# A change to a kernel

A Trainium2 kernel in Tile for eight cores. Each change is traced through the code before it is run; then its result is given, and at the end why.

## The inputs

From the reference program:

~~~python
D_MODEL = 2048
BATCH = 1
SEQ = 256
DEPTH = 1
PLE_DIM = 256
CHUNK = 128
SGU_GROUPS = 8
SGU_GROUP_DIM = 128
SGU_WIDTH = SGU_GROUPS * SGU_GROUP_DIM
SB_HEADS = 8
SB_HEAD_DIM = 128
SB_WIDTH = SB_HEADS * SB_HEAD_DIM
Q_BLOCK = 128
FFN_HIDDEN = ((8 * D_MODEL + 3 * 256 - 1) // (3 * 256)) * 256
EPS = 1e-6
IN_COLS = 2 * SGU_WIDTH + 3 * SB_WIDTH + 2 * D_MODEL
N_MEM = 256
D_MIX = D_MODEL
D_CONV = 3 * D_MIX // 8
D_POOL = 3 * D_MIX // 8
D_XATT = D_MIX // 4
CONV_HEAD_DIM = 128
CONV_HEADS = D_CONV // CONV_HEAD_DIM
CONV_WIDTH = 3
POOL_WINDOWS = (2, 4, 8, 16)
POOL_GROUPS = len(POOL_WINDOWS)
POOL_GROUP_DIM = D_POOL // POOL_GROUPS
XATT_HEADS = 4
XATT_HEAD_DIM = D_XATT // XATT_HEADS
D_FF = ((8 * D_MODEL // 3 + 255) // 256) * 256
FFN_CONV_WIDTH = 3
D_IN = 3 * D_CONV + D_POOL + D_XATT
_drawn_inputs = setup_float32
def setup_float32(seed=0):
    out = dict(first_inputs(seed))
    for name, value in second_inputs(seed + 1).items():
        if name != "x":
            out[name + "_2"] = value
    return out
def setup_float32(seed=0):
    import zlib
    import numpy as np
    out = dict(_drawn_inputs(seed))
    spreads = {}
    factors = {'sgu_norm_g': 4.246,
     'q_norm_g': 6.023,
     'k_norm_g': 6.213,
     'ple_norm_g': 6.022,
     'g_mem_2': 8.0,
     'pool_scale_2': 8.798,
     'ffn_conv_b_2': 26.861,
     'g_ffn_2': 5.13}
    for name, (base, spread) in spreads.items():
        noise = np.random.default_rng([zlib.crc32(name.encode()), seed]).standard_normal(out[name].shape)
        drawn = base * np.exp(spread * noise) if base else spread * noise
        out[name] = __import__('jax').numpy.asarray(drawn.astype(out[name].dtype))
    for name, factor in factors.items():
        out[name] = (out[name] * factor).astype(out[name].dtype)
    return out
def setup_inputs():
    return {k: jnp.asarray(v).astype(jnp.bfloat16) for k, v in setup_float32(0).items()}
~~~

## The kernel

This version passes the check below. Parts that the changes do not touch are left out, as marked.

~~~python
from concourse import mybir
import concourse.bass as bass
import numpy as np
import ml_dtypes
AF = mybir.ActivationFunctionType
ALU = mybir.AluOpType
AX = mybir.AxisListType
BF = mybir.dt.bfloat16
F32 = mybir.dt.float32
CORES = ("core_a", "core_b", "hbm")
EPS = 1e-6
# ... lines 12 to 20 stand in the diff
    return {
        "sgu_norm_g": (None, c, None),
        "w_s": (None, c, None, None),
# ... lines 24 to 49 left out
def kernel(tc, ins, outs):
    nc = tc.nc
# ... lines 52 to 63 stand in the diff
        pp = es.enter_context(tc.psum_pool(name="ps", bufs=1))
        def sb(shape, dt=BF, name=None, tag=None, bufs=None):
            kw = {}
            for sh, n, names in SHARED:
                if name in names:
                    tag, bufs = sh, n
            if tag:
                kw["tag"] = tag
            if bufs:
                kw["bufs"] = bufs
            return pool.tile(shape, dt, name=name, **kw)
        def mmps(shape, dt=F32, name="mm"):
            return pp.tile(shape, dt, name=name, tag="mm", bufs=4)
        def tpps(shape, dt=F32, name="tp"):
            return pp.tile(shape, dt, name=name, tag="tp", bufs=2)
# ... lines 79 to 124 stand in the diff
        wg = R0[:, 10240:10240 + 8192].rearrange("p (k n) -> p k n", k=16)
        win = ins["w_in"][0].rearrange("(k p) n -> p k n", p=128)
        for k0 in range(0, 16, 4):
# ... lines 128 to 130 left out
        for k0 in range(0, 16, 8):
            wdma(wu[:, k0:k0 + 8, :], win[:, k0:k0 + 8, bass.ds(pid * 128, 128)])
        for k0 in range(0, 16, 8):
# ... lines 134 to 136 left out
        xc = sb([128, 2, 256], name="xc")
# ... lines 138 to 141 left out
        for t, nm in enumerate(("w_up_a", "w_up_b")):
            wdma(wab[:, t], ins[nm][0].rearrange("(k p) n -> p k n", p=128))
        for k0 in range(0, 16, 8):
            wdma(wo[:, k0:k0 + 8], ins["w_o"][0].rearrange("(k p) n -> p k n", p=128)[:, k0:k0 + 8])
        def load_ffn_in(w, src):
# ... lines 147 to 155 stand in the diff
                wdma(w[:, k0], r[:, k0])
            wdma(w[0:64, 5], src[640:704])
# ... lines 158 to 241 stand in the diff
            return sb([128, 2, 8], F32, name=name)
        class Ex:
            def __init__(self, name, stat):
# ... lines 245 to 247 left out
                self.cm = tc.collective(replica_groups=groups, shared_outs=outs_,
                                        sems=4 if stat else 2, stream="s" + name)
            def __enter__(self):
                self.cc = self.cm.__enter__()
                return self
            def __exit__(self, *a):
                return self.cm.__exit__(*a)
            def send(self, h, tile):
                cc = self.cc
                inc = cc.remote_dma_broadcast_einops(self.g[:, h], tile, remote_sem=cc.sems[h],
                                                     repeat="R p f -> S p R f")
                cc.wait_inc(cc.sems[h], inc, acquire=[self.g[:, h]])
            def send_stat(self, h, tile):
                cc = self.cc
                inc = cc.remote_dma_broadcast_einops(self.st[:, h], tile, remote_sem=cc.sems[2 + h],
                                                     repeat="R p -> S p R" if len(tile.shape) == 1 else "R p f -> S p (R f)")
                cc.wait_inc(cc.sems[2 + h], inc, acquire=[self.st[:, h]])
        def send_x(ex, h, xf, gcols):
            xg = sb([128, 2, T], name="xg", tag="xg", bufs=2)
            for j in range(2):
                V.tensor_scalar(xg[:, j, :], xf[:, j, :], pc[:, gcols + j:gcols + j + 1], None, op0=ALU.mult)
            ex.send(h, xg[:].rearrange("p a t -> p (a t)"))
            sq = sb([128, 2, T], name="sq", tag="sq", bufs=2)
            S.activation(sq[:], xf[:], AF.Square)
            sp = smps([128, 1])
            for j in range(2):
                P.matmul(sp[:], sq[:, j, :], ones_b[:], start=(j == 0), stop=(j == 1))
            ssb = sb([128, 1], F32, name="ssb", tag="ssb", bufs=2)
            V.tensor_copy(ssb[:], sp[:])
            ex.send_stat(h, ssb[:])
        def rstd_of(ex, h, bc=True):
            tot = sb([128, 1], F32, name="tot", tag="tot", bufs=2)
            V.tensor_reduce(tot[:], ex.st[:, h, :], axis=AX.X, op=ALU.add)
            rc = sb([128, 1], F32, name="rc", tag="rc", bufs=4)
# ... lines 282 to 296 stand in the diff
        tg = []
        with ex1:
            Y = [None, None]
            gv = [None, None]
            uT = [None, None]
            for h in range(2):
                hs = slice(h * T, (h + 1) * T)
                ps = mmps([128, 512])
                for k in range(16):
                    P.matmul(ps[:], hT[:, k, hs], wq[:, k, :], start=(k == 0), stop=(k == 15))
                ss = sb([128, 2], F32, name="ssqk", tag="ssqk", bufs=2)
                jk = sb([128, 2, 128], name="jk", tag="jk", bufs=2)
# ... lines 309 to 317 stand in the diff
                rv = sb([128, 1], F32, name="rv", tag="rv", bufs=2)
                rms_pow(rv[:], ssv[:], 128, 1)
# ... lines 320 to 326 stand in the diff
                for j in range(2):
                    P.transpose(tq[:, j, :], qn[:, j, :], identf[:])
                qT = sb([128, T], F32, name="qT", tag="qT", bufs=2)
                S.copy(qT[:], tq[:, 0, :])
                V.tensor_scalar(kTs[:, hs], tq[:, 1, :], gqk[:], None, op0=ALU.mult)
# ... lines 332 to 344 stand in the diff
                P.matmul(z[:, 0:nk], qT[:], kTs[:, 0:nk], start=True, stop=True)
                th = sb([128, 256], F32, name="th", tag="th", bufs=2)
                S.activation(th[:, 0:nk], z[:, 0:nk], AF.Tanh, scale=0.5)
                V.tensor_scalar(th[:, 0:nk], th[:, 0:nk], 0.5, 0.5, op0=ALU.mult, op1=ALU.add)
                V.tensor_tensor(th[:, nk - 128:nk], th[:, nk - 128:nk], strict[:], op=ALU.mult)
                om = sb([128, 256], F32, name="om", tag="om", bufs=2)
# ... lines 351 to 353 left out
                V.tensor_tensor_scan(pr[:, 0:nk][:, ::-1], om[:, 0:nk][:, ::-1], om[:, 0:nk][:, ::-1], 1.0,
                                     op0=ALU.mult, op1=ALU.bypass)
                wt = sb([128, 256], name="wt", tag="wt", bufs=2)
# ... lines 357 to 363 stand in the diff
                for j in range(h + 1):
                    P.matmul(py[:], va[:, j, :], wT[:, j, :], start=(j == 0), stop=(j == h))
                S.copy(y[:, 1, :], py[:])
                Y[h] = y
            for h in range(2):
                hs = slice(h * T, (h + 1) * T)
                pg = mmps([128, 4, T])
                for j in range(4):
# ... lines 372 to 379 stand in the diff
        ex2 = Ex("m", False)
        with ex2:
            for h in range(2):
                yg = ex1.g[:, h].rearrange("p r (a t) -> p r a t", a=2)
                ps = mmps([128, 4, T])
                for a in range(2):
                    for j in range(2):
# ... lines 387 to 393 stand in the diff
                ex2.send(h, mg[:].rearrange("p a t -> p (a t)"))
        def kr(ex, h):
            return ex.g[:, h].rearrange("p r (a t) -> p (r a) t", a=2)
        ex3 = Ex("x1", True)
        x1 = []
        with ex3:
            for h in range(2):
                g = kr(ex2, h)
                ps = mmps([128, 2, T])
                for j in range(2):
                    for k in range(16):
                        P.matmul(ps[:, j, :], wo[:, k, j * 128:(j + 1) * 128], g[:, k, :],
                                 start=(k == 0), stop=(k == 15))
# ... lines 407 to 413 stand in the diff
        def hid_cols(w, k, kind, i):
            o = {"g": 0, "m": 640, "u": 768}[kind] + i * 128
# ... lines 416 to 425 left out
        for h in range(2):
# ... lines 427 to 444 stand in the diff
                        S.activation(sg[:], ev[:], AF.Silu)
                else:
                    b0 = 0 if gi == 1 else 3
# ... lines 448 to 456 left out
        for k0 in range(0, 16, 8):
            wdma(wpg[:, k0:k0 + 8], ins["w_ple_gate"][0].rearrange("(k p) n -> p k n", p=128)[:, k0:k0 + 8])
        wdma(wpl[:], ins["w_ple"][0].rearrange("(k p) n -> p k n", p=128))
        pt_ = sb([128, 2, 256], name="pt_")
        wdma(pt_[:], ins["p"][0, 0].rearrange("(h p) n -> p h n", p=128))
        i2 = ins["w_in_2"][0].rearrange("(k p) n -> p k n", p=128)
        for k0 in range(0, 16, 8):
# ... lines 464 to 466 left out
        mem = sb([128, 2, 2048], name="mem", tag="xm")
# ... lines 468 to 472 left out
        o2 = ins["w_out_2"][0]
        wdma(wo2[0:96, :, 0, :], o2[0:768].rearrange("(r p) n -> p r n", p=96))
# ... lines 475 to 482 stand in the diff
        R0b = sb([128, 22528], name="R0b", tag="R0")
        wup = R0b[:].rearrange("p (k n) -> p k n", k=16)
# ... lines 485 to 504 stand in the diff
                    c0 = (q * 4 + b) * 128
# ... lines 506 to 509 left out
                if q % 2 == 0:
                    S.copy(flat[:, q * 4:q * 4 + 4, :], ps[:])
# ... lines 512 to 522 stand in the diff
        for j in range(2):
# ... lines 524 to 526 left out
        ex5 = Ex("x2", True)
        x2 = []
# ... lines 529 to 546 stand in the diff
        for h in range(2):
# ... lines 548 to 550 left out
        pwT = sb([96, 2, 8, 96], name="pwT", tag="xm")
# ... lines 552 to 561 stand in the diff
                for dh in range(2):
                    P.matmul(ps[:, i, :], pwT[:, dh, 2 * g4 + i, :], wpr[0:96, 2 * g4 + dh, :],
                             start=(dh == 0), stop=(dh == 1))
            S.copy(wo2[0:96, 2 * g4:2 * g4 + 2, 1, :], ps[:])
        ex6 = Ex("x3", True)
        x3 = []
        with ex6:
            for h in range(2):
# ... lines 570 to 576 left out
                t0 = sb([128, 2, T], F32, name="t0", tag="t0", bufs=2)
                V.tensor_tensor(t0[:], ps[:], bc3(rb[:], 2), op=ALU.mult)
                S.activation(t0[:], t0[:], AF.Tanh, scale=0.5)
                V.scalar_tensor_tensor(t0[:], t0[:], 1.0, pleh[:, :, h * T:(h + 1) * T], op0=ALU.add, op1=ALU.mult)
# ... lines 581 to 588 stand in the diff
        with ex7:
            for h in range(2):
                g = kr(ex6, h)
                rc, rb = rstd_of(ex6, h)
# ... lines 593 to 599 stand in the diff
                    P.matmul(pspv[:], g[:, k, :], wi2[:, k, 288:384], start=(k == 0), stop=(k == 15))
                V.tensor_scalar(pvn[h][:], pspv[:], rc[:], None, op0=ALU.mult)
# ... lines 602 to 609 left out
                ee = sb([128, 256], F32, name="ee", tag="ee", bufs=2)
# ... lines 611 to 614 left out
                pb = sb([128, 256], name="pb", tag="pb", bufs=2)
# ... lines 616 to 622 stand in the diff
                pa = smps([128, 2, T])
# ... lines 624 to 628 left out
                psc = mmps([96, 3, T])
                for j in (1, 2, 0):
# ... lines 631 to 644 stand in the diff
                if h:
                    P.matmul(pl[:], pvn[0][:], band[:, 2, :], start=False, stop=True)
                S.copy(M[0:96, 1, :], pl[:])
                ex7.send(h, M[:].rearrange("p a t -> p (a t)"))
        ex8 = Ex("x4", True)
        x4t = []
        wo2f = wo2.rearrange("p r a n -> p (r a) n")
        with ex8:
            for h in range(2):
                g = kr(ex7, h)
                ps = mmps([128, 2, T])
                for j in range(2):
                    for k in range(16):
                        P.matmul(ps[:, j, :], wo2f[:, k, j * 128:(j + 1) * 128], g[:, k, :],
# ... lines 659 to 665 stand in the diff
                xt4 = sb([128, 256], F32, name=f"xt4{h}")
                S.copy(xt4[:], tp[:].rearrange("p a t -> p (a t)"))
                x4t.append(xt4)
        yb = sb([128, 11, 2 + 256], name="yb")
# ... lines 670 to 674 left out
        for h in range(2):
            g = kr(ex8, h)
            rc, rb = rstd_of(ex8, h)
            act = sb([128, 6, T], name="act", tag="act", bufs=2)
            o = 2 + h * T
            sg = None
            for gi, blocks in enumerate(GROUPS):
# ... lines 682 to 688 stand in the diff
                V.tensor_tensor(yb[:, b0:b0 + nb, o:o + T], ps[:, 0:nb, :], bc3(rb[:], nb), op=ALU.mult)
                if gi == 2:
                    V.tensor_tensor(yb[:, 10, o:o + T], ps[:, 2, :], rb[:], op=ALU.mult)
# ... lines 692 to 708 stand in the diff
                        S.activation(sg[:], c[:], AF.Silu)
                else:
                    a0 = 0 if gi == 1 else 3
# ... lines 712 to 717 stand in the diff
                for k in range(6):
# ... lines 719 to 735 stand in the diff
                jf = sb([128, 256], name="jf", tag="jf", bufs=2)
# ... lines 737 to 739 left out
        for h in range(2):
            rc, _ = rstd_of(exf, h, bc=False)
            ob = sb([128, 2048], name=f"ob{h}", tag=("xm", "hT")[h])
            V.tensor_scalar(ob[:], exf.g[:, h].rearrange("p r f -> p (r f)"), rc[:], None, op0=ALU.mult)
            nc.sync.dma_start(out=out[0, h * 128:(h + 1) * 128, :], in_=ob[:])
~~~

## The check

Each version is built for the chip and then run in the instruction-level simulator with its race detector on. The run must end, and the outputs must be finite and agree with the reference within bounds. A version can fail by a data race, a semaphore race, a deadlock, NaN or inf, wrong values, a read of memory that it has not written, or a refusal by the build. The simulator fills memory that was never written with NaN and refuses most reads of bytes that still belong to an earlier tile. Tile gives a tile its slot at its first write; tiles of one tag take their slots in the order in which the code first writes them, while other ready work may be reordered; a deadlock over slots is found when the kernel is built. The race detector takes semaphore waits and drains, with what follows from them, as order. Queue order serves between TensorE's matmuls and transposes, except in the row-tile case below; on another engine it does not order a compute instruction's write after an earlier compute instruction's read, whatever the distance. It also counts as data races, when nothing orders them, two engines on one PSUM bank and 32-partition quadrant, reads included; two matmuls from different row tiles of one tiling mode into one bank and quadrant; and two Pool instructions in which different Q7 cores both read or both write the same 16 partitions, the cores being counted from each operand's start partition. A wait on an engine's compute instruction covers its earlier compute instructions. Most reads of SBUF or PSUM bytes last written under another tensor's name are refused, padding included.

## Change 1, to the kernel above

~~~diff
--- before.py
+++ after.py
@@ -12,9 +12,9 @@
 T = 128
 HID = 704
 SHARED = (
-    ("f1", 6, ('xc', 'th', 'om', 'ee', 't0', 'x5', 'm4', 'qn')),
-    ("f2", 6, ('ev', 'cc', 'c1', 'c0', 'sg', 'zc')),
-    ("h5", 10, ('wt', 'wT', 'sq', 'qT', 'pb', 'pbT', 'mg', 'jk', 'jf', 'gvt', 'fo', 'dg', 'cv', 'Y', 'M', 'xg')),
+    ("f1", 6, ('pt_', 'pT', 'xc', 'th', 'om', 'ee', 't0', 'x5', 'm4', 'qn')),
+    ("f2", 5, ('plwa', 'plwb', 'ev', 'cc', 'c1', 'c0', 'sg', 'zc')),
+    ("h5", 11, ('ym', 'ut', 'us', 'qb', 'um', 'wt', 'wT', 'sq', 'qT', 'pb', 'pbT', 'mg', 'jk', 'jf', 'gvt', 'fo', 'dg', 'cv', 'Y', 'M', 'xg')),
 )
 def input_shard_spec():
     c = CORES
@@ -52,12 +52,10 @@
     out = outs[0]
     V, S, G, P = nc.vector, nc.scalar, nc.gpsimd, nc.tensor
     groups = [list(range(8))]
-    identb_d = nc.inline_tensor(np.eye(128).astype(ml_dtypes.bfloat16), name="identb")
-    identf_d = nc.inline_tensor(np.eye(128, dtype=np.float32), name="identf")
+    ii = np.arange(128)
+    consts = np.concatenate([np.eye(128), ii[:, None] <= ii[None, :], ii[None, :] < ii[:, None]], 1)
+    consts_d = nc.inline_tensor(consts.astype(ml_dtypes.bfloat16), name="consts")
     bands_d = nc.inline_tensor(_bands().astype(ml_dtypes.bfloat16), name="bands")
-    ii = np.arange(128)
-    strict_d = nc.inline_tensor((ii[None, :] < ii[:, None]).astype(np.float32), name="strict")
-    upper_d = nc.inline_tensor((ii[:, None] <= ii[None, :]).astype(ml_dtypes.bfloat16), name="upper")
     from contextlib import ExitStack
     with ExitStack() as es:
         pool = es.enter_context(tc.sbuf_pool(name="sb", bufs=1))
@@ -79,46 +77,66 @@
         def smps(shape, dt=F32, name="sm"):
             return pp.tile(shape, dt, name=name, tag="sm", bufs=2)
         stream = []
-        DEPTH = 4
+        AHEAD_NS = 3300
         def wdma(o, i):
             d = nc.sync.dma_start(out=o, in_=i)
-            if len(stream) >= DEPTH:
-                tc.add_manual_dep(
-                    d.ins, stream[-DEPTH].ins.name,
-                    mybir.DependencyInfo(mybir.DependencyClass.Sync, mybir.DependencyReason.DATA),
-                    reason="bounded weight stream",
-                )
-            stream.append(d)
+            n = 1
+            for v in o.shape:
+                n *= v
+            run = i.shape[-1] * 2
+            ns = n * 2 / 330.0 * (2 if run < 512 else 1)
+            ahead = ns
+            for prev, pns in reversed(stream):
+                if ahead > AHEAD_NS:
+                    tc.add_manual_dep(
+                        d.ins, prev.ins.name,
+                        mybir.DependencyInfo(mybir.DependencyClass.Sync, mybir.DependencyReason.DATA),
+                        reason="bounded weight stream",
+                    )
+                    break
+                ahead += pns
+            stream.append((d, ns))
             return d
+        x_d = ins["x"][0]
+        cst = sb([128, 384], name="cst")
+        nc.sync.dma_start(out=cst[:], in_=consts_d[:])
+        identb, upper = cst[:, 0:128], cst[:, 128:256]
+        arow = sb([16, 128], name="arow")
+        nc.scalar.dma_start(out=arow[:], in_=ins["attn_norm_g"][0].rearrange("(k p) -> k p", p=128))
+        xt = sb([128, 2, 2048], name="xt", tag="xm")
+        for h in range(2):
+            wdma(xt[:, h, :], x_d[h * 128:(h + 1) * 128, :])
         pid = nc.sync.partition_id()
-        x_d = ins["x"][0]
-        xt = sb([128, 2, 2048], name="xt", tag="xm")
-        for h in range(2):
-            wdma(xt[:, h, :], x_d[h * 128:(h + 1) * 128, :])
-        identb = sb([128, 128], name="identb_s")
-        S.dma_start(out=identb[:], in_=identb_d[:])
-        prow = sb([128, 128], name="prow")
-        V.memset(prow[:], 0.0)
-        def prow_dma(eng, r0, n, src):
-            return eng.dma_start(out=prow[r0:r0 + n, 0:src.shape[-1]], in_=src)
-        prow_dma(S, 0, 16, ins["attn_norm_g"][0].rearrange("(k p) -> k p", p=128))
-        identf = sb([128, 128], F32, name="identf_s")
-        S.dma_start(out=identf[:], in_=identf_d[:])
-        prow_dma(S, 40, 1, ins["q_norm_g"][:, :])
-        prow_dma(S, 41, 1, ins["k_norm_g"][:, :])
-        prow_dma(S, 42, 1, ins["sgu_norm_g"][0])
-        prow_dma(S, 32, 2, ins["ffn_norm_g"][0].rearrange("(k p) -> k p", p=128))
-        prow_dma(S, 34, 2, ins["ple_norm_g"][0].rearrange("(k p) -> k p", p=128))
-        prow_dma(S, 36, 2, ins["g_mix_2"][0].rearrange("(k p) -> k p", p=128))
-        prow_dma(S, 38, 2, ins["g_ffn_2"][0].rearrange("(k p) -> k p", p=128))
-        strict = sb([128, 128], F32, name="strict_s")
-        S.dma_start(out=strict[:], in_=strict_d[:])
-        upper = sb([128, 128], name="upper_s")
-        S.dma_start(out=upper[:], in_=upper_d[:])
+        gpid = nc.gpsimd.partition_id()
+        prowA = sb([32, 128], name="prowA")
+        V.memset(prowA[:], 0.0)
+        prowB = sb([80, 128], name="prowB")
+        V.memset(prowB[:], 0.0)
+        def prow_dma(tile, r0, n, src):
+            return G.dma_start(out=tile[r0:r0 + n, 0:src.shape[-1]], in_=src)
+        prow_dma(prowA, 8, 1, ins["q_norm_g"][:, :])
+        prow_dma(prowA, 9, 1, ins["k_norm_g"][:, :])
+        prow_dma(prowA, 10, 1, ins["sgu_norm_g"][0])
         ws_raw = sb([128, 128], name="ws_raw")
-        S.dma_start(out=ws_raw[:], in_=ins["w_s"][0, 0])
+        G.dma_start(out=ws_raw[:], in_=ins["w_s"][0, 0])
         bs_bc = sb([128, 128], name="bs_bc")
-        S.dma_start(out=bs_bc[:], in_=ins["b_s"][0, 0:1, :].to_broadcast([128, 128]))
+        G.dma_start(out=bs_bc[:], in_=ins["b_s"][0, 0:1, :].to_broadcast([128, 128]))
+        for i, nm in enumerate(("ffn_norm_g", "ple_norm_g", "g_mix_2", "g_ffn_2")):
+            prow_dma(prowA, 2 * i, 2, ins[nm][0].rearrange("(k p) -> k p", p=128))
+        prow_dma(prowB, 0, 16, ins["g_mem_2"][0].rearrange("(k p) -> k p", p=128))
+        prow_dma(prowB, 16, 3, ins["conv_w_2"][0])
+        prow_dma(prowB, 19, 8, ins["pool_scale_2"][0].rearrange("(k p) -> k p", p=96))
+        for j in range(4):
+            src = ins["ffn_conv_w_2"][0, j] if j < 3 else ins["ffn_conv_b_2"][0]
+            for half in range(2):
+                G.dma_start(
+                    out=prowB[27 + 11 * j + 5 * half:32 + 11 * j + 5 * half, :],
+                    in_=src[bass.ds(gpid * HID + half * 5632, 640)].rearrange("(k p) -> k p", p=128))
+                G.dma_start(
+                    out=prowB[37 + 11 * j:38 + 11 * j, 64 * half:64 * half + 64],
+                    in_=src[bass.ds(gpid * HID + half * 5632 + 640, 64)].unsqueeze(0))
+        gfin = sb([128, 256], name="gfin")
+        G.dma_start(out=gfin[:], in_=ins["g_final_2"][:].unsqueeze(0).to_broadcast([128, 256]))
         R0 = sb([128, 22528], name="R0", tag="R0")
         wq = R0[:, 0:16 * 512].rearrange("p (k n) -> p k n", k=16)
         wu = R0[:, 8192:8192 + 2048].rearrange("p (k n) -> p k n", k=16)
@@ -147,9 +165,9 @@
             r = src.rearrange("(k p) n -> p k n", p=128)
             for c0, cn, o, half in ((0, 384, 0, 0), (0, 384, 768, 1), (384, 320, 384, 0), (640, 64, 704, 1),
                                     (384, 256, 1152, 1)):
-                for k0 in range(0, 16, 8):
-                    wdma(w[:, k0:k0 + 8, o:o + cn],
-                         r[:, k0:k0 + 8, bass.ds(pid * HID + half * 5632 + c0, cn)])
+                for k0 in range(0, 16, 4):
+                    wdma(w[:, k0:k0 + 4, o:o + cn],
+                         r[:, k0:k0 + 4, bass.ds(pid * HID + half * 5632 + c0, cn)])
         def load_ffn_out(w, src):
             r = src[0:640].rearrange("(k p) n -> p k n", p=128)
             for k0 in range(5):
@@ -158,84 +176,84 @@
         R2 = sb([128, 22528], name="R2a", tag="R2")
         wfi = R2[:].rearrange("p (k n) -> p k n", k=16)
         load_ffn_in(wfi, ins["w_ffn_in"][0])
-        prow_dma(S, 16, 16, ins["g_mem_2"][0].rearrange("(k p) -> k p", p=128))
-        prow_dma(S, 43, 3, ins["conv_w_2"][0])
-        prow_dma(S, 46, 8, ins["pool_scale_2"][0].rearrange("(k p) -> k p", p=96))
-        for j in range(4):
-            src = ins["ffn_conv_w_2"][0, j] if j < 3 else ins["ffn_conv_b_2"][0]
-            for half in range(2):
-                nc.sync.dma_start(
-                    out=prow[54 + 11 * j + 5 * half:59 + 11 * j + 5 * half, :],
-                    in_=src[bass.ds(pid * HID + half * 5632, 640)].rearrange("(k p) -> k p", p=128))
-                nc.sync.dma_start(
-                    out=prow[64 + 11 * j:65 + 11 * j, 64 * half:64 * half + 64],
-                    in_=src[bass.ds(pid * HID + half * 5632 + 640, 64)].unsqueeze(0))
-        gfin = sb([128, 256], name="gfin")
-        S.dma_start(out=gfin[:], in_=ins["g_final_2"][:].unsqueeze(0).to_broadcast([128, 256]))
         ones_f = sb([128, 128], F32, name="ones_f")
         V.memset(ones_f[:], 1.0)
         ones_b = sb([128, 1], name="ones_b")
         V.memset(ones_b[:], 1.0)
         mhalf = sb([128, 4], F32, name="mhalf")
         V.memset(mhalf[:], -0.5)
-        arow = sb([16, 128], name="arow")
-        S.dma_start(out=arow[:], in_=ins["attn_norm_g"][0].rearrange("(k p) -> k p", p=128))
+        identf = sb([128, 128], F32, name="identf")
+        V.tensor_copy(identf[:], identb)
+        strict = sb([128, 128], F32, name="strict")
+        V.tensor_copy(strict[:], cst[:, 256:384])
         ga_ps = smps([128, 16], BF)
-        P.transpose(ga_ps[:], arow[:], identb[0:16, 0:16])
+        P.transpose(ga_ps[:], arow[:], cst[0:16, 0:16])
         ga_col = sb([128, 16], F32, name="ga_col")
         V.tensor_copy(ga_col[:], ga_ps[:])
         def rms_pow(dst, ss, n, width):
             tmp = sb([128, width], F32, name="rmstmp", tag=f"rmstmp{width}", bufs=3)
             V.tensor_scalar(tmp[:], ss, 1.0 / n, EPS, op0=ALU.mult, op1=ALU.add)
             G.tensor_tensor(out=dst, in0=tmp[:], in1=mhalf[:, 0:width], op=ALU.pow)
-        def norm_transpose(src, dstT, gcol, hs=(0, 1)):
-            rs = []
-            for h in hs:
-                ss = sb([128, 1], F32, name="ss", tag="ss", bufs=4)
-                junk = dstT[:, 8 * h:8 * h + 8, :].rearrange("p k t -> p (k t)")
-                if h == 0:
-                    S.activation(junk, src[:, h, :], AF.Square, accum_out=ss[:])
+        def row_bc(rc):
+            dg = sb([128, 128], F32, name="dg", tag="dg", bufs=2)
+            V.tensor_scalar(dg[:], identf[:], rc[:], None, op0=ALU.mult)
+            rp = smps([128, T])
+            P.matmul(rp[:], ones_f[:], dg[:], start=True, stop=True)
+            rb = sb([128, T], F32, name="rb", tag="rb", bufs=3)
+            V.tensor_copy(rb[:], rp[:])
+            return rb
+        def sumsq_rows(src, junk, h):
+            ss = sb([128, 1], F32, name="ss", tag="ss", bufs=4)
+            if h == 0:
+                S.activation(junk, src[:, h, :], AF.Square, accum_out=ss[:])
+            else:
+                V.scalar_tensor_tensor(junk, src[:, h, :], 1.0, src[:, h, :],
+                                       op0=ALU.mult, op1=ALU.mult, accum_out=ss[:])
+            rr = sb([128, 1], F32, name="rr", tag="rr", bufs=4)
+            rms_pow(rr[:], ss[:], 2048, 1)
+            return rr
+        def transpose_rows(src, dstT, gcol, h):
+            for b in range(2):
+                tp = tpps([128, 8, 128], BF)
+                for j in range(8):
+                    k = b * 8 + j
+                    P.transpose(tp[:, j, :], src[:, h, k * 128:(k + 1) * 128], identb)
+                if b == 0:
+                    V.tensor_tensor(dstT[:, 0:8, h * T:(h + 1) * T], tp[:],
+                                    gcol[:, 0:8].unsqueeze(2).to_broadcast([128, 8, T]), op=ALU.mult)
                 else:
-                    V.scalar_tensor_tensor(junk, src[:, h, :], 1.0, src[:, h, :],
-                                           op0=ALU.mult, op1=ALU.mult, accum_out=ss[:])
-                rr = sb([128, 1], F32, name="rr", tag="rr", bufs=4)
-                rms_pow(rr[:], ss[:], 2048, 1)
-                rs.append(rr)
-            for h in hs:
-                rr = rs[h]
-                V.tensor_scalar(src[:, h, :], src[:, h, :], rr[:], None, op0=ALU.mult)
-                for b in range(2):
-                    tp = tpps([128, 8, 128], BF)
                     for j in range(8):
-                        k = b * 8 + j
-                        P.transpose(tp[:, j, :], src[:, h, k * 128:(k + 1) * 128], identb[:])
-                    if b == 0:
-                        V.tensor_tensor(dstT[:, 0:8, h * T:(h + 1) * T], tp[:],
-                                        gcol[:, 0:8].unsqueeze(2).to_broadcast([128, 8, T]), op=ALU.mult)
-                    else:
-                        for j in range(8):
-                            S.activation(dstT[:, 8 + j, h * T:(h + 1) * T], tp[:, j, :], AF.Copy,
-                                         scale=gcol[:, 8 + j:9 + j])
+                        S.activation(dstT[:, 8 + j, h * T:(h + 1) * T], tp[:, j, :], AF.Copy,
+                                     scale=gcol[:, 8 + j:9 + j])
+        def bc3(ap, n):
+            return ap.unsqueeze(1).to_broadcast([ap.shape[0], n, ap.shape[1]])
         hT = sb([128, 16, 256], name="hT", tag="hT")
-        norm_transpose(xt, hT, ga_col)
-        pc_ps = smps([128, 128], BF)
-        P.transpose(pc_ps[:], prow[:], identb[:])
-        pc = sb([128, 128], F32, name="pc")
+        for h in range(2):
+            transpose_rows(xt, hT, ga_col, h)
+        xjunk = sb([128, 2048], name="xjunk", tag="G", bufs=3)
+        rx = [sumsq_rows(xt, xjunk[:], h) for h in range(2)]
+        rbx = [row_bc(rx[h]) for h in range(2)]
+        rx2 = []
+        for h in range(2):
+            t = sb([128, 1], F32, name=f"rx2{h}")
+            V.tensor_scalar(t[:], rx[h][:], rx[h][:], 1.0 / 128, op0=ALU.mult, op1=ALU.mult)
+            rx2.append(t)
+        pc_ps = smps([128, 32], BF)
+        P.transpose(pc_ps[:], prowA[:], cst[0:32, 0:32])
+        pc = sb([128, 32], F32, name="pc")
         V.tensor_copy(pc[:], pc_ps[:])
-        pcb = sb([128, 128], name="pcb")
-        V.tensor_copy(pcb[:], pc_ps[:])
         wsT = sb([128, 128], name="wsT")
         ws_ps = smps([128, 128], BF)
-        P.transpose(ws_ps[:], ws_raw[:], identb[:])
-        V.tensor_tensor(wsT[:], ws_ps[:], upper[:], op=ALU.mult)
+        P.transpose(ws_ps[:], ws_raw[:], identb)
+        V.tensor_tensor(wsT[:], ws_ps[:], upper, op=ALU.mult)
         xr = [sb([128, 2, T], F32, name=f"xr{h}", tag=f"xf{h}", bufs=2) for h in range(2)]
         for h in range(2):
             tp = tpps([128, 2, 128], BF)
             for j in range(2):
-                P.transpose(tp[:, j, :], xc[:, h, j * 128:(j + 1) * 128], identb[:])
+                P.transpose(tp[:, j, :], xc[:, h, j * 128:(j + 1) * 128], identb)
             V.tensor_copy(xr[h][:], tp[:])
         gqk = sb([128, 1], F32, name="gqk")
-        V.tensor_scalar(gqk[:], pc[:, 40:41], pc[:, 41:42], 128.0 ** -0.5, op0=ALU.mult, op1=ALU.mult)
+        V.tensor_scalar(gqk[:], pc[:, 8:9], pc[:, 9:10], 128.0 ** -0.5, op0=ALU.mult, op1=ALU.mult)
         def gbuf(name):
             return sb([128, 2, 8, 256], name=name, tag="G", bufs=3)
         def statbuf(name):
@@ -282,15 +300,7 @@
             rms_pow(rc[:], tot[:], 2048, 1)
             if not bc:
                 return rc, None
-            dg = sb([128, 128], F32, name="dg", tag="dg", bufs=2)
-            V.tensor_scalar(dg[:], identf[:], rc[:], None, op0=ALU.mult)
-            rp = smps([128, T])
-            P.matmul(rp[:], ones_f[:], dg[:], start=True, stop=True)
-            rb = sb([128, T], F32, name="rb", tag="rb", bufs=3)
-            V.tensor_copy(rb[:], rp[:])
-            return rc, rb
-        def bc3(ap, n):
-            return ap.unsqueeze(1).to_broadcast([ap.shape[0], n, ap.shape[1]])
+            return rc, row_bc(rc)
         kTs = sb([128, 256], F32, name="kTs")
         va = sb([128, 2, 128], name="va")
         ex1 = Ex("y", False)
@@ -309,9 +319,12 @@
                 for j in range(2):
                     S.activation(jk[:, j, :], ps[:, j * 128:(j + 1) * 128], AF.Square, accum_out=ss[:, j:j + 1])
                 rqk = sb([128, 2], F32, name="rqk", tag="rqk", bufs=2)
-                rms_pow(rqk[:], ss[:], 128, 2)
+                rt = sb([128, 2], F32, name="rt", tag="rt", bufs=2)
+                V.tensor_scalar(rt[:], ss[:], rx2[h][:], EPS, op0=ALU.mult, op1=ALU.add)
+                G.tensor_tensor(out=rqk[:], in0=rt[:], in1=mhalf[:, 0:2], op=ALU.pow)
+                V.tensor_scalar(rqk[:], rqk[:], rx[h][:], None, op0=ALU.mult)
                 gvt = sb([128, 128], F32, name="gvt", tag="gvt", bufs=2)
-                S.activation(gvt[:], ps[:, 384:512], AF.Gelu_apprx_tanh)
+                S.activation(gvt[:], ps[:, 384:512], AF.Gelu_apprx_tanh, scale=rx[h][:])
                 ssv = sb([128, 1], F32, name="ssv", tag="ssv", bufs=2)
                 jv = sb([128, 128], name="jv", tag="jv", bufs=2)
                 S.activation(jv[:], gvt[:], AF.Square, accum_out=ssv[:])
@@ -320,7 +333,7 @@
                 qn = sb([128, 2, 128], F32, name="qn", tag="qn", bufs=2)
                 for j in range(2):
                     V.tensor_scalar(qn[:, j, :], ps[:, j * 128:(j + 1) * 128], rqk[:, j:j + 1], None, op0=ALU.mult)
-                V.tensor_copy(va[:, h, :], ps[:, 256:384])
+                V.tensor_scalar(va[:, h, :], ps[:, 256:384], rx[h][:], None, op0=ALU.mult)
                 vn = sb([128, 128], name="vn", tag="vn", bufs=2)
                 V.tensor_scalar(vn[:], gvt[:], rv[:], None, op0=ALU.mult)
                 tq = tpps([128, 2, 128])
@@ -332,13 +345,15 @@
                 pu = mmps([128, T])
                 for k in range(16):
                     P.matmul(pu[:], wu[:, k, :], hT[:, k, hs], start=(k == 0), stop=(k == 15))
-                ut = sb([128, T], name="ut", tag="ut", bufs=2)
-                S.activation(ut[:], pu[:], AF.Gelu_apprx_tanh)
+                ut = sb([128, T], F32, name="ut", tag="ut", bufs=2)
+                us = sb([128, T], F32, name="us", tag="us", bufs=2)
+                V.tensor_tensor(us[:], pu[:], rbx[h][:], op=ALU.mult)
+                S.activation(ut[:], us[:], AF.Gelu_apprx_tanh)
                 y = sb([128, 2, T], name="Y", tag="Y", bufs=2)
                 pm = smps([128, T])
                 P.matmul(pm[:], vn[:], wsT[:], start=True, stop=True)
-                ym = sb([128, T], name="ym", tag="ym", bufs=2)
-                V.scalar_tensor_tensor(ym[:], pm[:], pc[:, 42:43], bs_bc[:], op0=ALU.mult, op1=ALU.add)
+                ym = sb([128, T], F32, name="ym", tag="ym", bufs=2)
+                V.scalar_tensor_tensor(ym[:], pm[:], pc[:, 10:11], bs_bc[:], op0=ALU.mult, op1=ALU.add)
                 V.tensor_tensor(y[:, 0, :], ym[:], ut[:], op=ALU.mult)
                 nk = (h + 1) * 128
                 z = tpps([128, 256])
@@ -357,7 +372,7 @@
                 V.tensor_tensor(wt[:, 0:nk], th[:, 0:nk], pr[:, 1:nk + 1], op=ALU.mult)
                 tw = tpps([128, 2, 128], BF)
                 for j in range(h + 1):
-                    P.transpose(tw[:, j, :], wt[:, j * 128:(j + 1) * 128], identb[:])
+                    P.transpose(tw[:, j, :], wt[:, j * 128:(j + 1) * 128], identb)
                 wT = sb([128, 2, 128], name="wT", tag="wT", bufs=2)
                 V.tensor_copy(wT[:, 0:h + 1, :], tw[:, 0:h + 1, :])
                 py = smps([128, T])
@@ -372,8 +387,9 @@
                     for k in range(16):
                         P.matmul(pg[:, j, :], wg[:, k, j * 128:(j + 1) * 128], hT[:, k, hs],
                                  start=(k == 0), stop=(k == 15))
-                t = sb([128, 4, T], name="tg", tag="tg", bufs=2)
-                S.activation(t[:], pg[:], AF.Tanh, scale=0.5)
+                t = sb([128, 4, T], F32, name="tg", tag="tg", bufs=2)
+                V.tensor_tensor(t[:], pg[:], bc3(rbx[h][:], 4), op=ALU.mult)
+                S.activation(t[:], t[:], AF.Tanh, scale=0.5)
                 tg.append(t)
             for h in range(2):
                 ex1.send(h, Y[h][:].rearrange("p a t -> p (a t)"))
@@ -387,7 +403,7 @@
                         for r in range(8):
                             P.matmul(ps[:, 2 * a + j, :], wab[:, a, r, j * 128:(j + 1) * 128], yg[:, r, a, :],
                                      start=(r == 0), stop=(r == 7))
-                m4 = sb([128, 4, T], name="m4", tag="m4", bufs=2)
+                m4 = tg[h]
                 V.scalar_tensor_tensor(m4[:], tg[h][:], 1.0, ps[:], op0=ALU.add, op1=ALU.mult)
                 mg = sb([128, 2, T], name="mg", tag="mg", bufs=2)
                 V.tensor_tensor(mg[:], m4[:, 0:2, :], m4[:, 2:4, :], op=ALU.add)
@@ -407,7 +423,7 @@
                 xf = sb([128, 2, T], F32, name=f"x1{h}", tag=f"xf{h}", bufs=2)
                 V.scalar_tensor_tensor(xf[:], ps[:], 0.5, xr[h][:], op0=ALU.mult, op1=ALU.add)
                 x1.append(xf)
-                send_x(ex3, h, xf, 32)
+                send_x(ex3, h, xf, 0)
         R1b = sb([128, 12288], name="R1b", tag="R1")
         wfo = R1b[:].rearrange("p (k n) -> p k n", k=6)
         load_ffn_out(wfo, ins["w_ffn_out"][0])
@@ -427,18 +443,18 @@
             g = kr(ex3, h)
             rc, rb = rstd_of(ex3, h)
             act = sb([128, 6, T], name="act", tag="act", bufs=2)
-            sg = sb([128, 3, T], name="sg", tag="sg", bufs=2)
+            sg = sb([128, 3, T], F32, name="sg", tag="sg", bufs=2)
             for gi, blocks in enumerate(GROUPS):
                 n = len(blocks)
                 ps = ffn_up_group(wfi, g, blocks)
-                ev = sb([128, 3, T], name="ev", tag="ev", bufs=3)
+                ev = sb([128, 3, T], F32, name="ev", tag="ev", bufs=3)
                 V.tensor_tensor(ev[:, 0:n, :], ps[:], bc3(rb[:], n), op=ALU.mult)
                 if gi in (0, 2):
                     if gi == 2:
-                        sg = sb([128, 3, T], name="sg", tag="sg", bufs=2)
+                        sg = sb([128, 3, T], F32, name="sg", tag="sg", bufs=2)
                         S.activation(sg[:, 0:2, :], ev[:, 0:2, :], AF.Silu)
                         S.activation(sg[0:64, 2, :], ev[0:64, 2, :], AF.Silu)
-                        um = sb([64, T], name="um", tag="um", bufs=2)
+                        um = sb([64, T], F32, name="um", tag="um", bufs=2)
                         S.copy(um[:], ev[64:128, 2, :])
                         V.tensor_tensor(act[0:64, 5, :], sg[0:64, 2, :], um[:], op=ALU.mult)
                     else:
@@ -475,8 +491,9 @@
         for a in range(2):
             wdma(wo2[96:128, :, a, :], o2[1536:2048].rearrange("(r a p) n -> a p r n", p=32, a=2)[a])
         wdma(wpr[0:96], o2[768:1536].rearrange("(r p) n -> p r n", p=96))
-        plw = sb([96, 8, 192], name="plw")
-        wdma(plw[:], ins["pool_w_2"][0].rearrange("g (i p) d -> p (g i) d", p=96))
+        plw = [sb([96, 4, 192], name="plw" + c) for c in "ab"]
+        for i in range(2):
+            wdma(plw[i][:], ins["pool_w_2"][0, 2 * i:2 * i + 2].rearrange("g (i p) d -> p (g i) d", p=96))
         band = sb([128, 3, 128], name="band")
         wdma(band[:], bands_d[:].rearrange("g s n -> (g s) n")[bass.ds((pid // 2) * 128, 128), :]
              .rearrange("s (a t) -> s a t", a=3))
@@ -485,20 +502,28 @@
         load_ffn_in(wup, ins["w_up_2"][0])
         class Rs:
             def __init__(self, name):
-                both = gbuf("src" + name)
-                self.src = [both[:, h] for h in range(2)]
-                self.dst = [sb([128, 256], name=f"dst{name}{h}", tag="rdst", bufs=2) for h in range(2)]
-                self.cms = [tc.collective(replica_groups=groups, shared_ins=[self.src[h]],
-                                          shared_outs=[self.dst[h][:]], sems=1, stream=f"r{name}{h}")
-                            for h in range(2)]
+                self.src = gbuf("src" + name)
+                self.dst = gbuf("dst" + name)
+                self.cm = tc.collective(replica_groups=groups, shared_outs=[self.dst[:]], sems=2, stream="r" + name)
+            def __enter__(self):
+                self.cc = self.cm.__enter__()
+                return self
+            def __exit__(self, *a):
+                return self.cm.__exit__(*a)
             def go(self, h):
-                with self.cms[h] as cc:
-                    inc = cc.remote_dma_broadcast_einops(self.dst[h][:], self.src[h], remote_sem=cc.sems[0],
-                                                         reduce="R p S f -> S p f", op=ALU.add)
-                    cc.wait_inc(cc.sems[0], inc, acquire=[self.dst[h][:]], acquire_for_writing=[self.src[h]])
+                cc = self.cc
+                inc = cc.remote_dma_broadcast_einops(self.dst[:, h], self.src[:, h], remote_sem=cc.sems[h],
+                                                     rearrange="R p S f -> S p R f")
+                cc.wait_inc(cc.sems[h], inc, acquire=[self.dst[:, h]])
+            def total(self, h):
+                ps = mmps([128, 256])
+                for r in range(8):
+                    P.matmul(ps[:], identb, self.dst[:, h, r, :], start=(r == 0), stop=(r == 7))
+                return ps
         rs1 = Rs("f")
-        for h in range(2):
-            flat = rs1.src[h].rearrange("p s (a t) -> p (s a) t", a=2)
+        rs1.__enter__()
+        for h in range(2):
+            flat = rs1.src[:, h].rearrange("p s (a t) -> p (s a) t", a=2)
             for q in range(4):
                 ps = mmps([128, 4, T])
                 for b in range(4):
@@ -512,11 +537,12 @@
                 else:
                     V.tensor_copy(flat[:, q * 4:q * 4 + 4, :], ps[:])
             rs1.go(h)
+        rs1.__exit__(None, None, None)
         pT = sb([128, 2, 256], name="pT")
         tp = tpps([128, 2, 2, 128], BF)
         for h in range(2):
             for j in range(2):
-                P.transpose(tp[:, j, h, :], pt_[:, h, j * 128:(j + 1) * 128], identb[:])
+                P.transpose(tp[:, j, h, :], pt_[:, h, j * 128:(j + 1) * 128], identb)
         V.tensor_copy(pT[:], tp[:].rearrange("p j h t -> p j (h t)"))
         pleh = sb([128, 2, 256], name="pleh")
         ps = mmps([128, 2, 256])
@@ -529,18 +555,26 @@
         with ex5:
             for h in range(2):
                 xf = sb([128, 2, T], F32, name=f"x2{h}", tag=f"xf{h}", bufs=2)
-                V.tensor_tensor(xf[:], x1[h][:], rs1.dst[h][:].rearrange("p (a t) -> p a t", a=2), op=ALU.add)
+                V.tensor_tensor(xf[:], x1[h][:], rs1.total(h)[:].rearrange("p (a t) -> p a t", a=2), op=ALU.add)
                 x2.append(xf)
-                send_x(ex5, h, xf, 34)
+                send_x(ex5, h, xf, 2)
         R1c = sb([128, 12288], name="R1c", tag="R1")
         wdn = R1c[:].rearrange("p (k n) -> p k n", k=6)
         load_ffn_out(wdn, ins["w_down_2"][0])
         mT = sb([128, 16, 256], name="mT", tag="hT")
-        norm_transpose(mem, mT, pc[:, 16:32])
+        pB_ps = smps([128, 80], BF)
+        P.transpose(pB_ps[:], prowB[:], cst[0:80, 0:80])
+        pcB = sb([128, 80], F32, name="pcB")
+        V.tensor_copy(pcB[:], pB_ps[:])
+        for h in range(2):
+            rm = sumsq_rows(mem, mT[:, 8 * h:8 * h + 8, :].rearrange("p k t -> p (k t)"), h)
+            V.tensor_scalar(mem[:, h, :], mem[:, h, :], rm[:], None, op0=ALU.mult)
+        for h in range(2):
+            transpose_rows(mem, mT, pcB[:, 0:16], h)
         ps = mmps([128, 256])
         for k in range(16):
             P.matmul(ps[:], wkv[:, k, 0:128], mT[:, k, :], start=(k == 0), stop=(k == 15))
-        kT2 = sb([128, 256], name="kT2")
+        kT2 = sb([128, 256], F32, name="kT2")
         V.tensor_copy(kT2[:], ps[:])
         v2 = sb([128, 2, 64], name="v2")
         ps = mmps([128, 2, 64])
@@ -552,10 +586,10 @@
         for dh in range(2):
             tp = tpps([96, 8, 96], BF)
             for gi in range(8):
-                P.transpose(tp[:, gi, :], plw[:, gi, dh * 96:(dh + 1) * 96], identb[0:96, 0:96])
+                P.transpose(tp[:, gi, :], plw[gi // 4][:, gi % 4, dh * 96:(dh + 1) * 96], cst[0:96, 0:96])
             for g4 in range(4):
                 V.tensor_scalar(pwT[:, dh, 2 * g4:2 * g4 + 2, :], tp[:, 2 * g4:2 * g4 + 2, :],
-                                pc[0:96, 46 + 2 * g4 + dh:47 + 2 * g4 + dh], None, op0=ALU.mult)
+                                pcB[0:96, 19 + 2 * g4 + dh:20 + 2 * g4 + dh], None, op0=ALU.mult)
         for g4 in range(4):
             ps = mmps([96, 2, 256])
             for i in range(2):
@@ -581,8 +615,8 @@
                 xf = sb([128, 2, T], F32, name=f"x3{h}", tag=f"xf{h}", bufs=2)
                 V.tensor_tensor(xf[:], t0[:], x2[h][:], op=ALU.add)
                 x3.append(xf)
-                send_x(ex6, h, xf, 36)
-        ccx = sb([96, 2 + 256], name="ccx")
+                send_x(ex6, h, xf, 4)
+        ccx = sb([96, 2 + 256], F32, name="ccx")
         V.memset(ccx[:, 0:2], 0.0)
         pvn = [sb([128, 96], name=f"pvn{h}") for h in range(2)]
         ex7 = Ex("mix", False)
@@ -593,7 +627,7 @@
                 psq = mmps([128, 512])
                 for k in range(16):
                     P.matmul(psq[:, 0:T], wi2[:, k, 384:512], g[:, k, :], start=(k == 0), stop=(k == 15))
-                qb = sb([128, T], name="qb", tag="qb", bufs=2)
+                qb = sb([128, T], F32, name="qb", tag="qb", bufs=2)
                 V.tensor_copy(qb[:], psq[:, 0:T])
                 pspv = mmps([128, 96])
                 for k in range(16):
@@ -616,7 +650,7 @@
                 V.tensor_scalar(pb[:], ee[:], rsm[:], None, op0=ALU.mult)
                 tp = tpps([128, 2, 128], BF)
                 for j in range(2):
-                    P.transpose(tp[:, j, :], pb[:, j * 128:(j + 1) * 128], identb[:])
+                    P.transpose(tp[:, j, :], pb[:, j * 128:(j + 1) * 128], identb)
                 pbT = sb([128, 2, 128], name="pbT", tag="pbT", bufs=2)
                 V.tensor_copy(pbT[:], tp[:])
                 M = sb([128, 2, T], name="M", tag="M", bufs=2)
@@ -631,14 +665,14 @@
                     for k in range(16):
                         P.matmul(psc[:, j, :], wi2[:, k, j * 96:(j + 1) * 96], g[:, k, :],
                                  start=(k == 0), stop=(k == 15))
-                zc = sb([96, 3, T], name="zc", tag="zc", bufs=2)
+                zc = sb([96, 3, T], F32, name="zc", tag="zc", bufs=2)
                 V.tensor_tensor(zc[:], psc[:], bc3(rb[0:96, :], 3), op=ALU.mult)
                 o = 2 + h * T
                 V.tensor_tensor(ccx[:, o:o + T], zc[:, 1, :], zc[:, 2, :], op=ALU.mult)
                 cv = sb([96, T], F32, name="cv", tag="cv", bufs=2)
-                V.tensor_scalar(cv[:], ccx[:, o:o + T], pc[0:96, 45:46], None, op0=ALU.mult)
-                V.scalar_tensor_tensor(cv[:], ccx[:, o - 1:o - 1 + T], pc[0:96, 44:45], cv[:], op0=ALU.mult, op1=ALU.add)
-                V.scalar_tensor_tensor(cv[:], ccx[:, o - 2:o - 2 + T], pc[0:96, 43:44], cv[:], op0=ALU.mult, op1=ALU.add)
+                V.tensor_scalar(cv[:], ccx[:, o:o + T], pcB[0:96, 18:19], None, op0=ALU.mult)
+                V.scalar_tensor_tensor(cv[:], ccx[:, o - 1:o - 1 + T], pcB[0:96, 17:18], cv[:], op0=ALU.mult, op1=ALU.add)
+                V.scalar_tensor_tensor(cv[:], ccx[:, o - 2:o - 2 + T], pcB[0:96, 16:17], cv[:], op0=ALU.mult, op1=ALU.add)
                 V.tensor_tensor(M[0:96, 0, :], cv[:], zc[:, 0, :], op=ALU.mult)
                 pl = smps([96, T])
                 P.matmul(pl[:], pvn[h][:], band[:, h, :], start=True, stop=(h == 0))
@@ -659,7 +693,7 @@
                                  start=(k == 0), stop=(k == 15))
                 xf = sb([128, 2, T], F32, name=f"x4{h}", tag=f"xf{h}", bufs=2)
                 V.tensor_tensor(xf[:], ps[:], x3[h][:], op=ALU.add)
-                send_x(ex8, h, xf, 38)
+                send_x(ex8, h, xf, 6)
                 tp = tpps([128, 2, 128])
                 for j in range(2):
                     P.transpose(tp[:, j, :], xf[:, j, :], identf[:])
@@ -682,7 +716,7 @@
                 n = len(blocks)
                 ps = ffn_up_group(wup, g, blocks)
                 b0 = BI[blocks[0]]
-                c = sb([128, 3, T], name="cc", tag="cc", bufs=2)
+                c = sb([128, 3, T], F32, name="cc", tag="cc", bufs=2)
                 c1 = sb([128, 3, T], name="c1", tag="c1", bufs=2)
                 c0 = sb([128, 3, T], name="c0", tag="c0", bufs=2)
                 nb = n - 1 if gi == 2 else n
@@ -692,17 +726,17 @@
                 for bi, blk in enumerate(blocks):
                     b = BI[blk]
                     S.activation(c[:, bi, :], yb[:, b, o:o + T], AF.Identity,
-                                 scale=pc[:, 54 + 22 + b:55 + 22 + b], bias=pc[:, 54 + 33 + b:55 + 33 + b])
-                    V.tensor_scalar(c1[:, bi, :], yb[:, b, o - 1:o - 1 + T], pc[:, 65 + b:66 + b], None, op0=ALU.mult)
-                    V.tensor_scalar(c0[:, bi, :], yb[:, b, o - 2:o - 2 + T], pc[:, 54 + b:55 + b], None, op0=ALU.mult)
+                                 scale=pcB[:, 49 + b:50 + b], bias=pcB[:, 60 + b:61 + b])
+                    V.tensor_scalar(c1[:, bi, :], yb[:, b, o - 1:o - 1 + T], pcB[:, 38 + b:39 + b], None, op0=ALU.mult)
+                    V.tensor_scalar(c0[:, bi, :], yb[:, b, o - 2:o - 2 + T], pcB[:, 27 + b:28 + b], None, op0=ALU.mult)
                 V.tensor_tensor(c1[:, 0:n, :], c1[:, 0:n, :], c0[:, 0:n, :], op=ALU.add)
                 V.tensor_tensor(c[:, 0:n, :], c[:, 0:n, :], c1[:, 0:n, :], op=ALU.add)
                 if gi in (0, 2):
-                    sg = sb([128, 3, T], name="sg", tag="sg", bufs=2)
+                    sg = sb([128, 3, T], F32, name="sg", tag="sg", bufs=2)
                     if gi == 2:
                         S.activation(sg[:, 0:2, :], c[:, 0:2, :], AF.Silu)
                         S.activation(sg[0:64, 2, :], c[0:64, 2, :], AF.Silu)
-                        um = sb([64, T], name="um", tag="um", bufs=2)
+                        um = sb([64, T], F32, name="um", tag="um", bufs=2)
                         S.copy(um[:], c[64:128, 2, :])
                         V.tensor_tensor(act[0:64, 5, :], sg[0:64, 2, :], um[:], op=ALU.mult)
                     else:
@@ -712,6 +746,7 @@
                     V.tensor_tensor(act[:, a0:a0 + n, :], sg[:, 0:n, :], c[:, 0:n, :], op=ALU.mult)
             act2.append(act)
         rs2 = Rs("d")
+        rs2.__enter__()
         for h in range(2):
             for q in range(4):
                 ps = mmps([128, 512])
@@ -719,17 +754,18 @@
                     kp = 128 if k < 5 else 64
                     P.matmul(ps[:], act2[h][0:kp, k, :], wdn[0:kp, k, q * 512:(q + 1) * 512],
                              start=(k == 0), stop=(k == 5))
-                dst = rs2.src[h][:, 2 * q:2 * q + 2, :].rearrange("p s f -> p (s f)")
+                dst = rs2.src[:, h, 2 * q:2 * q + 2, :].rearrange("p s f -> p (s f)")
                 if q % 2 == 0:
                     S.copy(dst, ps[:])
                 else:
                     V.tensor_copy(dst, ps[:])
             rs2.go(h)
+        rs2.__exit__(None, None, None)
         exf = Ex("fin", True)
         with exf:
             for h in range(2):
                 x5 = sb([128, 256], F32, name="x5", tag="x5", bufs=2)
-                V.tensor_tensor(x5[:], rs2.dst[h][:], x4t[h][:], op=ALU.add)
+                V.tensor_tensor(x5[:], rs2.total(h)[:], x4t[h][:], op=ALU.add)
                 fo = sb([128, 256], name="fo", tag="fo", bufs=2)
                 V.tensor_tensor(fo[:], x5[:], gfin[:], op=ALU.mult)
                 exf.send(h, fo[:])
~~~

### Trace

1. Hunks in order.
 - SHARED: `pt_`, `pT` join f1 (6). `plwa`, `plwb` join f2, cut from 6 to 5. `ym`, `ut`, `us`, `qb`, `um` join h5, now 11.
 - Constants: one `consts_d`, tile `cst`.
 - `wdma`: dependency chosen by time. `prow` becomes `prowA` [32] and `prowB` [80], filled from GpSimd with `gpid`.
 - `load_ffn_in`: chunks of 4.
 - `identf`, `strict` are copied from `cst`. The norm is split into `sumsq_rows`, `transpose_rows`, `row_bc`; `hT` stays unnormalised, with `rx`, `rbx`, `rx2` applied later; `xjunk` takes tag G. `pcb` goes.
 - ex1: scales, F32 `ut`, `us`, `ym`, `tg`; ex2: `m4 = tg[h]`.
 - Column indices; F32 `sg`, `ev`, `um`, `kT2`, `ccx`, `qb`, `zc`, `cc`.
 - `Rs`: the reducing DMA becomes an all-to-all into a G buffer plus `total` on TensorE.

2. Constants. `np.concatenate([np.eye(128), ii[:, None] <= ii[None, :], ii[None, :] < ii[:, None]], 1)` gives 384 columns: eye, old `upper`, old `strict`. `cst[:, 256:384]` is therefore strict. `identb` is now an AP, and the printed uses drop `[:]`. `cst[0:80, 0:80]` and `cst[0:96, 0:96]` are corners of the eye. All operands of those transposes are bf16. Their start partition is 0, so no second row tile appears.

3. Do parameter columns still match? `prow_dma(prowA, 2 * i, 2, ...)` puts ffn at 0, ple at 2, mix at 4, g_ffn at 6; `send_x` uses 0, 2, 4, 6 in that order. q, k, sgu are 8, 9, 10, as `gqk` and `ym` read. In `prowB`, g_mem is 0–15, read as `pcB[:, 0:16]`; conv is 16–18, and the taps read 18, 17, 16 where 45, 44, 43 stood. The pool scale base goes from 46 to 19. The ffn base goes from 54 to 27: tap 1 is 38, tap 2 is 49, bias is 60. For j=3, half=1 the rows are 65..69, and the shared row is 70, under 80. Every unwritten byte holds the memset, and `V.memset` precedes the DMAs on the same tile, an overlap Tile tracks. Indices agree.

4. `pcb` is deleted. No printed line reads it. The unprinted lines cannot be inspected.

5. `wdma` trips. Each x half has 128*2048 elements, 1589 ns. Trip 1 has no predecessors. On trip 2 `ahead` is 1589 and no dependency results. A long load with ns above 3300 depends on its immediate predecessor. Every dependency points backwards on one issuing queue, so these edges alone make no cycle. `load_ffn_in` with k0 = 0, 4, 8, 12 covers 16 blocks.

6. GpSimd DMAs: plain copies without cast, dynamic source from `gpid`, the register of the issuing engine. The Trainium skill's DMA page leaves plain DMAs to either generator. `to_broadcast` repeats a source, which that page permits.

7. Norm algebra. `hT` holds gain times x. For q and k, `rt = ss * rx2 + EPS` with rx2 = rx²/128 is the mean square of the normalised row; its -0.5 power times `rx` is the factor for raw `ps`. Rows of `ps` are tokens, so `scale=rx[h][:]` and the `va` scale are per partition. `pu` and `pg` have tokens on the free axis, and `rbx` is ones.T @ diag(rx), a row broadcast. Consistent. `xr` comes from raw `xc`.

8. Can the long-lived scalars exhaust tags? `rbx` holds 2 of 3 `rb` slots until the tg loop; the next `rb` comes in FFN1, after it. `rr` has 4 slots: rx takes two, the later `rm` two more. `dg` falls in h5 and is freed by its matmul.

9. h5, 11 slots, ex1. First writes for h=0: jk, gvt, qT, us, ut, ym, Y, wt, wT, nine slots after the dg pair. Each except Y is freed by an h=0 instruction that needs only earlier tiles or, for us, ut and ym, also a slot for ut or Y, which the 11 slots have beside the dg pair. At h=1, jk onward reuse them with Y0 held; Y1 makes two held. Each is at most 512 bytes: `[128, T]` F32 is 512, `um` on 64 partitions 512. No cycle.

10. f2, 5 slots of 1536 bytes. FFN1 per half writes ev, sg, ev, ev, sg, ev; an sg lives until the next group's product. Then plwa and plwb (4*192*2 = 1536) are loaded. Does the sync queue stall for good on them? They need only releases from FFN1, whose weights were issued earlier. They are read at `P.transpose(tp[:, gi, :], plw[gi // 4][:, gi % 4, ...])` before zc. Index gi = 2g+i matches the two halves. FFN2: gi=0 holds cc, c1, c0, sg; gi=1's cc takes the fifth; its c1 and c0 take slots freed by the two adds of gi=0. That advances.

11. f1, 6 slots of 1024 bytes: xc, qn, th, om, qn, th, om, pt_, pT, then t0, ee, x5. pt_ waits only on releases in ex1. Two may then be held; pt_ ends at its transposes, pT before ex6 by its place in front of `ex5`. Closed.

12. G, 3 slots of 8192 bytes: xjunk (4096), y, m, x1, then srcf, dstf, x2, x3, mix, x4, srcd, dstd, fin. xjunk is written by ScalarE for h=0, then VectorE for h=1, a write pair that Tile sees on one tile. x1 reuses a slot after xjunk. At rs1 x1 may still be held, while y ended at the `wab` matmuls and m at the `wo` matmuls: two slots for srcf and dstf in either order. x2 takes the x1 slot after FFN1. x3 takes srcf's or dstf's; srcf ends with this core's own sends and dstf with the totals, both in front of ex6. At rs2, x4's buffer is free for `fin`. No cycle.

13. The all-to-all. `rearrange="R p S f -> S p R f"`: the source `self.src[:, h]` is [128, 8, 256], p S f; the destination `self.dst[:, h]` is p R f, also [128, 8, 256]. Receiver S gets the piece each R meant for it, which is what `reduce="R p S f -> S p f"` summed. `wait_inc(cc.sems[h], ...)` gives each half its own semaphore out of `sems=2`, so h=1 increments cannot meet the h=0 wait.

14. `acquire_for_writing=[self.src[h]]` disappears with `shared_ins`. Can srcf be overwritten while still read? Its reader is now the local DMA instruction, given `self.src[:, h]` as input, an access Tile's history holds against the slot's release. The library code for this call is not printed; `rearrange=` rests on it.

15. `total`: eight bf16 matmuls, `identb` stationary, start at r=0, stop at r=7, into a bank of its own, [128, 256] F32 being 1024 bytes. `V.tensor_tensor(xf[:], x1[h][:], rs1.total(h)...)` has one PSUM input, which the Trainium skill's PSUM page allows. The dst read follows the acquire. The fp32 sum is no less accurate than before.

16. Dtypes. `qb` and `kT2` both turn F32, a matching matmul pair; the lines that multiply them are left out. `ccx`, `zc`, `cc`, `ev`, `sg` are read by VectorE and ScalarE in printed lines, with bf16 outputs in `act` and `M`. `m4 = tg[h]` is written in place element for element, then `mg` reads it. `pt_` and `xc` are bf16 as before.

17. Space. Growth: tg 2048, f2 3072, h5 512, kT2 512, ccx 516. Savings: pt_ and pT 2048, plw 3072, rdst 1024, the old ut, ym, um, qb 2048. The sum falls.

18. Weighing. Nothing found fails on the printed lines. Residual doubts are an unseen reader of `pcb` and the library's handling of the all-to-all. The riskiest new access is TensorE's read of `self.dst[:, h, r, :]`, closed by `cc.wait_inc(cc.sems[h], inc, acquire=[self.dst[:, h]])`. The forecast is a pass.

Verdict before the run: it passes the check (chance of passing: 80 in 100).

### Result

The version passed the check.

## Why change 1 passed

A near version was refused by the build:

~~~text
ValueError: Not enough space for pool "sb" with 221.53125 kb per partition, max_allocated=0 in MemoryType.SB. There was 207.8740234375 kb per partition left
Pool allocated at kernel.py:73
~~~

From that version to this one:

~~~diff
--- before.py
+++ after.py
@@ -13,7 +13,7 @@
 HID = 704
 SHARED = (
-    ("f1", 6, ('xc', 'th', 'om', 'ee', 't0', 'x5', 'm4', 'qn')),
-    ("f2", 6, ('ev', 'cc', 'c1', 'c0', 'sg', 'zc')),
-    ("h5", 10, ('wt', 'wT', 'sq', 'qT', 'pb', 'pbT', 'mg', 'jk', 'jf', 'gvt', 'fo', 'dg', 'cv', 'Y', 'M', 'xg')),
+    ("f1", 6, ('pt_', 'pT', 'xc', 'th', 'om', 'ee', 't0', 'x5', 'm4', 'qn')),
+    ("f2", 5, ('plwa', 'plwb', 'ev', 'cc', 'c1', 'c0', 'sg', 'zc')),
+    ("h5", 11, ('ym', 'ut', 'us', 'qb', 'um', 'wt', 'wT', 'sq', 'qT', 'pb', 'pbT', 'mg', 'jk', 'jf', 'gvt', 'fo', 'dg', 'cv', 'Y', 'M', 'xg')),
 )
 def input_shard_spec():
@@ -231,5 +231,5 @@
         for h in range(2):
             transpose_rows(xt, hT, ga_col, h)
-        xjunk = sb([128, 2048], name="xjunk", tag="xjunk")
+        xjunk = sb([128, 2048], name="xjunk", tag="G", bufs=3)
         rx = [sumsq_rows(xt, xjunk[:], h) for h in range(2)]
         rbx = [row_bc(rx[h]) for h in range(2)]
@@ -492,6 +492,7 @@
             wdma(wo2[96:128, :, a, :], o2[1536:2048].rearrange("(r a p) n -> a p r n", p=32, a=2)[a])
         wdma(wpr[0:96], o2[768:1536].rearrange("(r p) n -> p r n", p=96))
-        plw = sb([96, 8, 192], name="plw")
-        wdma(plw[:], ins["pool_w_2"][0].rearrange("g (i p) d -> p (g i) d", p=96))
+        plw = [sb([96, 4, 192], name="plw" + c) for c in "ab"]
+        for i in range(2):
+            wdma(plw[i][:], ins["pool_w_2"][0, 2 * i:2 * i + 2].rearrange("g (i p) d -> p (g i) d", p=96))
         band = sb([128, 3, 128], name="band")
         wdma(band[:], bands_d[:].rearrange("g s n -> (g s) n")[bass.ds((pid // 2) * 128, 128), :]
@@ -586,5 +587,5 @@
             tp = tpps([96, 8, 96], BF)
             for gi in range(8):
-                P.transpose(tp[:, gi, :], plw[:, gi, dh * 96:(dh + 1) * 96], cst[0:96, 0:96])
+                P.transpose(tp[:, gi, :], plw[gi // 4][:, gi % 4, dh * 96:(dh + 1) * 96], cst[0:96, 0:96])
             for g4 in range(4):
                 V.tensor_scalar(pwT[:, dh, 2 * g4:2 * g4 + 2, :], tp[:, 2 * g4:2 * g4 + 2, :],
~~~

The narrow place is SBUF space. The near version's pool needs 221.53125 kb against 207.8740234375 kb, an excess of about 13.66 kb, so the build refuses it and no program exists.

The lines that differ take back 15 kb per partition:
- `xjunk` with `tag="G", bufs=3` borrows an exchange slot and ends its private 4096 bytes.
- The halves of `plw`, 4*192*2 = 1536 bytes each, fit f2 slots and remove 3072.
- `pt_` and `pT` in f1 remove 2048.
- f2 going from 6 slots to 5 removes 1536.
- `ym`, `ut`, `us`, `qb` and `um` in h5 remove five pairs of 512 bytes, 5120, while the eleventh h5 slot adds 512.

The net is 15360 bytes. That leaves about 206.53 kb, some 1.34 kb under the limit; this total is computed, not printed by a run.

The rule is the message's: the pool must fit what is left per partition. Sharing is safe here because each tag's slots come free through earlier work. `xjunk`, for instance, is dead once `sumsq_rows` has run for both halves, before the exchange buffer of `x1`, the fourth tile of G's three slots, needs the first reuse. The accepted build confirms that no slot deadlock arises.

On a chip. No chip run of this version is shown, and a pass in the simulator leaves that open.

The trace in hindsight. The forecast was right. Step 17 decides it: listed growth 2048+3072+512+512+516 = 6660 bytes, savings 2048+3072+1024+2048 = 8192. It left out `cst` (+256), `prowB` (+256) and the smaller `pc`/`pcB` with `pcb` gone (-320), and a few small tiles; the sum still falls by about 1.3 kb, so its conclusion holds. Step 12 checked `xjunk` in G for order only. 

Steps 4 and 16 rested on left-out lines, step 14 on unprinted library code. Step 14 holds: `rearrange=` is a push, so this core's own send reads the source, where `reduce=` let peers pull it. The result settles the doubts on `pcb`, the F32 `qb` and `kT2` pair, and slot cycles in f1, f2, h5 and G.

To carry over. When a change widens tiles to F32 and adds buffers in a nearly full SBUF pool, add up the slot bytes by tag, growth and savings alike, and check that each tile moved into a shared tag fits its slot and is released by earlier work.
